# A change to a kernel

A Trainium2 kernel in Tile. Each change is traced through the code before it is run; then its result is given, and at the end why.

## The inputs

From the reference program:

~~~python
D_MODEL = 1024
BATCH = 1
SEQ = 512
DEPTH = 1
MLA_HEADS = D_MODEL // 128
QK_NOPE_DIM = 64
QK_ROPE_DIM = 32
V_HEAD_DIM = 64
Q_LORA_RANK = 3 * D_MODEL // 8
KV_LORA_RANK = D_MODEL // 4
MLA_WIDTH = MLA_HEADS * V_HEAD_DIM
CONV_CHANNELS = D_MODEL - MLA_WIDTH
CONV_WIDTH = 31
ROPE_THETA = 10000.0
Q_BLOCK = 128
N_EXPERTS = 16
CAPACITY_FACTOR = 2
D_FF_EXPERT = 2 * D_MODEL
IN_COLS = Q_LORA_RANK + KV_LORA_RANK + QK_ROPE_DIM + 2 * CONV_CHANNELS
DEEPNORM_ALPHA = (2.0 * DEPTH) ** 0.25
DEEPNORM_BETA = (8.0 * DEPTH) ** -0.25
LN_EPS = 1e-5
RMS_EPS = 1e-6
kernel_name = "hybrid_mla_conformer_ecmoe_deepnorm"
_drawn_inputs = setup_inputs
def setup_inputs(seed: int = 0) -> dict:
    key = jax.random.key(seed)
    ks = jax.random.split(key, 24)
    f32 = jnp.float32
    L = DEPTH
    def nrm(k, shape, scale):
        return jax.random.normal(k, shape, f32) * scale
    def gain(k, shape):
        return 1.0 + 0.02 * jax.random.normal(k, shape, f32)
    x = jax.random.normal(ks[0], (BATCH, SEQ, D_MODEL), f32)
    offsets = jax.random.randint(ks[1], (BATCH, 1), 0, 64, dtype=jnp.int32)
    positions = jnp.arange(SEQ, dtype=jnp.int32)[None, :] + offsets
    return {
        "x": x,
        "positions": positions,
        "emb_ln_g": gain(ks[2], (D_MODEL,)),
        "emb_ln_b": nrm(ks[3], (D_MODEL,), 0.02),
        "w_in": nrm(ks[4], (L, D_MODEL, IN_COLS), D_MODEL ** -0.5),
        "q_norm_g": gain(ks[5], (L, Q_LORA_RANK)),
        "w_qb": nrm(ks[6], (L, Q_LORA_RANK, MLA_HEADS * (QK_NOPE_DIM + QK_ROPE_DIM)), Q_LORA_RANK ** -0.5),
        "kv_norm_g": gain(ks[7], (L, KV_LORA_RANK)),
        "w_kvb": nrm(ks[8], (L, KV_LORA_RANK, MLA_HEADS * (QK_NOPE_DIM + V_HEAD_DIM)), KV_LORA_RANK ** -0.5),
        "conv_w": nrm(ks[9], (L, CONV_WIDTH, CONV_CHANNELS), CONV_WIDTH ** -0.5),
        "conv_b": nrm(ks[10], (L, CONV_CHANNELS), 0.02),
        "conv_ln_g": gain(ks[11], (L, CONV_CHANNELS)),
        "conv_ln_b": nrm(ks[12], (L, CONV_CHANNELS), 0.02),
        "w_o": nrm(ks[13], (L, MLA_WIDTH + CONV_CHANNELS, D_MODEL), D_MODEL ** -0.5 * DEEPNORM_BETA),
        "ln1_g": gain(ks[14], (L, D_MODEL)),
        "ln1_b": nrm(ks[15], (L, D_MODEL), 0.02),
        "w_router": nrm(ks[16], (L, D_MODEL, N_EXPERTS), D_MODEL ** -0.5),
        "w_gate": nrm(ks[17], (L, N_EXPERTS, D_MODEL, D_FF_EXPERT), D_MODEL ** -0.5),
        "w_up": nrm(ks[18], (L, N_EXPERTS, D_MODEL, D_FF_EXPERT), D_MODEL ** -0.5),
        "w_down": nrm(ks[19], (L, N_EXPERTS, D_FF_EXPERT, D_MODEL), D_FF_EXPERT ** -0.5 * DEEPNORM_BETA),
        "ln2_g": gain(ks[20], (L, D_MODEL)),
        "ln2_b": nrm(ks[21], (L, D_MODEL), 0.02),
    }
def setup_inputs(seed=0):
    import zlib
    import numpy as np
    out = dict(_drawn_inputs(seed))
    spreads = {}
    factors = {'q_norm_g': 8.0,
     'kv_norm_g': 8.0,
     'conv_b': 5.998,
     'conv_ln_g': 8.0,
     'conv_ln_b': 22.964,
     'ln1_g': 2.67,
     'ln1_b': 2.792,
     'ln2_g': 8.75,
     'ln2_b': 8.124}
    for name, (base, spread) in spreads.items():
        noise = np.random.default_rng([zlib.crc32(name.encode()), seed]).standard_normal(out[name].shape)
        drawn = base * np.exp(spread * noise) if base else spread * noise
        out[name] = __import__('jax').numpy.asarray(drawn.astype(out[name].dtype))
    for name, factor in factors.items():
        out[name] = (out[name] * factor).astype(out[name].dtype)
    return out
~~~

## The kernel

This version passes the check below. Parts that the changes do not touch are left out, as marked.

~~~python
from contextlib import ExitStack, contextmanager
import concourse.bass as bass
import concourse.tile as tile
from concourse import mybir
from concourse._compat import with_exitstack
F32 = mybir.dt.float32
F32R = mybir.dt.float32r
BF16 = mybir.dt.bfloat16
I32 = mybir.dt.int32
AF = mybir.ActivationFunctionType
OP = mybir.AluOpType
AX = mybir.AxisListType
D, S, TT, DC = 1024, 512, 4, 8
HEADS, NOPE, ROPE, VD = 8, 64, 32, 64
QR, KVR, CC, CW = 384, 256, 512, 31
E, CAP, FF = 16, 64, 2048
ALPHA = 2.0 ** 0.25
LN_EPS, RMS_EPS = 1e-5, 1e-6
QK_SCALE = (NOPE + ROPE) ** -0.5
MAGIC = 12582912.0
INV_2PI = 0.15915494309189535
PI_LO = 3.1415925
PREFETCH, LATE = 22, 14
IDLE = 4, 4, 7, 7, 4
TAIL = 2
RANK_AT = 0, 4
ORDER = (0, 0), (1, 0), (2, 0), (3, 0), (0, 1), (1, 1), (2, 1), (3, 1)
TAPS = ((0, 0), (0, 0), (4, 0), (4, 0))
WIN_GROUPS = (("a01", 672, 256), ("g01", 1184, 256), ("q1", 256, 256), ("q2", 512, 160), ("q0", 0, 256),
              ("a23", 928, 256), ("g23", 1440, 256))
def two_pi_parts():
    import numpy as np
    rest, parts = 2 * np.pi, []
    for bits in (8, 8, 8):
        e = int(np.floor(np.log2(rest)))
        q = 2.0 ** (e - bits + 1)
        p = float(np.floor(rest / q) * q)
        parts.append(p)
        rest -= p
    parts.append(float(np.float32(rest)))
    return parts
@with_exitstack
def layer_kernel(ctx, tc, x, positions, emb_ln_g, emb_ln_b, w_in, q_norm_g, w_qb, kv_norm_g, w_kvb,
# ... lines 44 to 46 left out
    slots = ctx.enter_context(tc.tile_pool(name="slots", bufs=1))
    keep = ctx.enter_context(tc.tile_pool(name="keep", bufs=1))
    low = [0]
    @contextmanager
    def filler(after=0):
        saved = tc.cur_priority
        low[0] = max(low[0], 100000 + after)
        tc.cur_priority = low[0]
        yield
        low[0] = tc.cur_priority
        tc.cur_priority = saved
    def slot(i, dt=F32):
        return slots.tile([128, 2048], dt, name=f"s{i}")
    def quarters(t):
        return [t[:, j * 512:(j + 1) * 512] for j in range(4)]
    def bcast(v, n):
        return bass.AP(tensor=v.tensor, offset=v.offset, ap=[[0, 128], [1, n]])
    def rows(v, n):
        return bass.AP(tensor=v.tensor, offset=v.offset, ap=[[128, n], [1, 128]])
# ... lines 66 to 68 left out
    def take_slot():
        i = n_taken[0]
        n_taken[0] += 1
        if i < len(first_ring):
            return slot(first_ring[i])
        return slot(ring[(i - len(first_ring)) % len(ring)])
    def quarter_tile(q):
        return slots.tile([128, S], F32, name=f"q{q}")
    def pair_tile(dt=F32R):
        return slots.tile([128, 2, S], dt, name="sq", bufs=2)
# ... lines 79 to 109 left out
    ident = keep.tile([128, 128], F32, name="ident")
    nc.vector.tensor_scalar(ident, jp, 0.0, None, op0=OP.is_equal)
    before = keep.tile([128, 128], BF16, name="before")
    nc.vector.tensor_scalar(before, jp, 0.0, None, op0=OP.is_gt)
    halves = keep.tile([128, 128], F32, name="halves")
# ... lines 115 to 120 left out
    ag = keep.tile([128, TT, 2], F32, name="ag")
    nc.vector.tensor_copy(ag[:, :, 1], tok_i)
    second = keep.tile([128, 1], F32, name="second")
    nc.vector.tensor_scalar(second, ag[:, 0, 1:2], 64.0, None, op0=OP.is_ge)
    idx = keep.tile([128, 1], I32, name="idx")
    ones_b = keep.tile([128, 128], BF16, name="ones_b")
    nc.vector.memset(ones_b, 1.0)
    nc.gpsimd.iota(iota_i, pattern=[[1, CAP]], base=0, channel_multiplier=0)
    iota = keep.tile([128, CAP], F32, name="iota")
    nc.vector.tensor_copy(iota, iota_i)
    gb = keep.tile([128, 4 * DC], F32, name="gb")
    half_n = keep.tile([128, 1], F32, name="half_n")
    nc.vector.memset(half_n, -0.5)
    h1 = keep.tile([128, TT, D], F32, name="h1")
    aff = keep.tile([128, TT, E], F32, name="aff")
    pos = keep.tile([128, TT, E], F32, name="pos")
    first_ring = [14, 8, 9, 11, 17, 6, 15, 16, 12, 13, 0, 1, 18, 7, 10, 2, 3, 4, 5, 19]
    ring = [r for r in first_ring if r < 18]
    def rstd_of(mv):
        nc.gpsimd.tensor_scalar(mv[:, 2:3], mv[:, 1:2], LN_EPS, None, op0=OP.add)
        nc.gpsimd.tensor_tensor(mv[:, 2:3], mv[:, 2:3], half_n, op=OP.pow)
        nc.vector.scalar_tensor_tensor(mv[:, 3:4], mv[:, 0:1], -1.0, mv[:, 2:3], op0=OP.mult, op1=OP.mult)
    def split(hi, lo, src, eng):
        nc.scalar.activation(hi, src, AF.Identity)
        eng.tensor_tensor(lo, src, hi.bitcast(F32), op=OP.subtract)
    ordered = set()
    def tensor(ins):
        if nc.tensor in ordered:
            tc.keep_in_program_order(ins)
    def vector(ins):
        if nc.vector in ordered:
            tc.keep_in_program_order(ins)
    lost = keep.tile([128, 2, TT, TT + 1], F32, name="lost")
    nc.vector.memset(lost, 0.0)
    nc.vector.tensor_scalar(lost[:, :, :, TT], ag[:, None, :, 1].to_broadcast([128, 2, TT]), 1.0 - S, None, op0=OP.add)
    def compare(e, t, here, mask):
        tensor(nc.tensor.transpose(here, aff[:, t, e:e + 1].to_broadcast([128, 128]), ident))
        for u in range(t + 1):
            vector(nc.vector.scalar_tensor_tensor(mask[:, u], here, aff[:, u, e:e + 1], ones_b if u < t else before,
                                                  op0=OP.is_le, op1=OP.mult, accum_out=lost[:, e % 2, u, t:t + 1]))
    def count(t, sums, mask):
        for u in range(t + 1):
            tensor(nc.tensor.matmul(sums[:, t:t + 1], mask[:, u], ones_b[:, :1], start=u == 0, stop=u == t))
    def rank(e, sums):
        both = keep.tile([128, TT], F32, name="both", bufs=2)
        nc.vector.reduce_sum(both, lost[:, e % 2], axis=AX.X)
        nc.vector.tensor_tensor(pos[:, :, e], sums, both, op=OP.subtract)
    def mask_tile(pool):
        return pool.tile([128, TT, 128], BF16, name="mask", bufs=4)
    def mm3(p, a, b, start, stop, **kw):
        tensor(nc.tensor.matmul(p, a[0], b[0], start=start, stop=False, **kw))
        tensor(nc.tensor.matmul(p, a[0], b[1], start=False, stop=False, **kw))
        tensor(nc.tensor.matmul(p, a[1], b[0], start=False, stop=stop, **kw))
    with ExitStack() as pre:
        tp = pre.enter_context(tc.tile_pool(name="pre", bufs=1))
        ps = pre.enter_context(tc.tile_pool(name="pre_ps", bufs=1, space=bass.MemoryType.PSUM))
        def bank(kind="pj"):
            return ps.tile([128, 512], F32, name=kind, bufs={"pj": 3, "tr": 2, "st": 1, "cn": 1, "cv": 1}[kind])
        n_tmp = [0]
        def tmp():
            n_tmp[0] += 1
            return quarter_tile(n_tmp[0] % 4)
        lat = quarters(slot(18))
        s19 = slot(19)
        G, V = nc.gpsimd, nc.vector
        xv = [h1[:, t, :] for t in range(TT)]
        for t in range(TT):
            nc.sync.dma_start(xv[t], x[0, t * 128:(t + 1) * 128, :])
        vrows = [tp.tile([n, 128], F32, name=f"vrow{i}") for i, n in enumerate((16, 17))]
        row_of = lambda r: (0, r) if r < 16 else (1, r - 16) if r < 33 else (2, r - 33)
        col = {}
        def load_rows(vectors):
            r0 = sum(n for n, _ in col.values())
            for name, v, n in vectors:
                i, r = row_of(r0)
                nc.scalar.dma_start(vrows[i][r:r + n, :], rows(v, n))
                col[name] = (n, r0)
                r0 += n
        raws = {}
        win_slots = [(6, 7), (8, 9), (10, 11), (12, 13)]
        def load_win(g):
            name, c0, n = WIN_GROUPS[g]
            raw = slot(14 + g % 2)[:, :8 * n].rearrange("p (c n) -> p c n", c=8)
            src = w_in[0, :, c0:c0 + n].rearrange("(c p) n -> p c n", p=128)
            raws[g] = raw
            return [lambda a=a: nc.sync.dma_start(raw[:, 4 * a:4 * a + 4], src[:, 4 * a:4 * a + 4]) for a in range(2)]
        win = {}
        def split_win(g, engines):
            name, c0, n = WIN_GROUPS[g]
            raw = raws.pop(g)
            hi, lo = (slot(i, F32R).rearrange("p (c n) -> p c n", c=8) for i in win_slots[g % 4])
            for j in range(2):
                win[c0 + 128 * j] = (hi, lo, 128 * j)
                for a in range(2):
                    eng = engines[2 * j + a]
                    cs, ns = slice(4 * a, 4 * a + 4), slice(128 * j, 128 * j + 128)
                    if name == "q2" and j:
                        for c in range(4 * a, 4 * a + 4):
                            kb = raw[:, c, None, 128:160].to_broadcast([128, 4, ROPE])
                            h4, l4 = (z[:, c, 128:].rearrange("p (r n) -> p r n", r=4) for z in (hi, lo))
                            nc.scalar.activation(h4, kb, AF.Identity)
                            eng.tensor_tensor(l4, kb, h4.bitcast(F32), op=OP.subtract)
                    else:
                        split(hi[:, cs, ns], lo[:, cs, ns], raw[:, cs, ns], eng)
                    yield
# ... lines 226 to 231 left out
        vcol = tp.tile([128, 65], F32, name="vcol")
        def to_columns(a, b):
            pv = bank("cn")
            nc.tensor.transpose(pv[:, :b - a], vrows[row_of(a)[0]], ident[:b - a, :b - a])
            nc.vector.tensor_copy(vcol[:, a:b], pv[:, :b - a])
        to_columns(0, 16)
        def vc(name, i):
            return vcol[:, col[name][1] + i:col[name][1] + i + 1]
        ones_f = tmp()[:, :128]
        nc.vector.memset(ones_f, 1.0)
        zeros = tp.tile([32, 1], F32, name="zeros")
        nc.vector.memset(zeros, 0.0)
        ones_r = tp.tile([128, 128], F32R, name="ones_r")
        nc.vector.tensor_copy(ones_r, ones_f)
        for t in range(TT):
            st = tp.tile([128, 2, 6], F32, name="st", bufs=2)
            for a in range(2):
                nc.vector.bn_stats(st[:, a, :], xv[t][:, a * 512:(a + 1) * 512])
            mv = tp.tile([128, 4], F32, name="mve", bufs=4)
            nc.vector.bn_aggr(mv[:, 0:2], st)
            rstd_of(mv)
            if t % 2:
                nc.vector.tensor_scalar(xv[t], xv[t], mv[:, 2:3], mv[:, 3:4], op0=OP.mult, op1=OP.add)
            else:
                nc.scalar.activation(xv[t], xv[t], AF.Identity, scale=mv[:, 2:3], bias=mv[:, 3:4])
        hhi = quarters(slot(2, F32R)) + quarters(slot(3, F32R))
        hlo = quarters(slot(4, F32R)) + quarters(slot(5, F32R))
        hT = list(zip(hhi, hlo))
        sp0, sp1 = split_win(0, [V, G, G, G]), split_win(1, [V, G, G, G])
        for sp in (sp0, sp1, sp0, sp1):
            next(sp)
        for c in range(DC):
            p = bank("tr")
            for t in range(TT):
                nc.tensor.transpose(p[:, t * 128:(t + 1) * 128], xv[t][:, c * 128:(c + 1) * 128], ident)
            nc.scalar.activation(hhi[c], p, AF.Identity, scale=vc("eg", c), bias=vc("eb", c))
            hf = tmp()
            nc.vector.tensor_scalar(hf, p, vc("eg", c), vc("eb", c), op0=OP.mult, op1=OP.add)
            nc.vector.tensor_tensor(hlo[c], hf, hhi[c].bitcast(F32), op=OP.subtract)
        for sp in (sp0, sp1, sp0, sp1):
            next(sp, None)
        def project(c0, kind="pj"):
            p = bank(kind)
            hi, lo, j = win[c0]
            for c in range(DC):
                mm3(p, (hi[:, c, j:j + 128], lo[:, c, j:j + 128]), hT[c], c == 0, c == DC - 1)
            return p
        load_rows((("qg", q_norm_g, 3), ("kg", kv_norm_g, 2), ("cb", conv_b, 4), ("cg", conv_ln_g, 4),
                   ("cbb", conv_ln_b, 4)))
        cwrow = tmp()[:CW]
        nc.scalar.dma_start(cwrow, conv_w[0])
        rr = tp.tile([128, 2], F32, name="rr")
# ... lines 284 to 287 left out
        pw = bank("cn")
        cw = tp.tile([128, 4, CW], F32, name="cw")
# ... lines 290 to 292 left out
        HP = S + CW - 1
        hp = [s19[:, j * HP:(j + 1) * HP] if j < 3 else tp.tile([128, HP], F32, name="hp") for j in range(4)]
        cva = quarters(slot(16))
# ... lines 296 to 298 left out
        def glu(j, n_act, n_pe):
            pa = project(QR + KVR + ROPE + j * 128)
            pg = project(QR + KVR + ROPE + CC + j * 128)
            sg = tmp()
            nc.scalar.activation(sg, pg, AF.Tanh, scale=0.5)
            nc.vector.scalar_tensor_tensor(hp[j][:, CW // 2:CW // 2 + S], sg, 1.0, pa, op0=OP.add, op1=OP.mult)
            src = [hp[j][:, k:k + S] for k in range(CW)]
            w = [cw[:, j, k:k + 1] for k in range(CW)]
            part = bank("cv")
            for k in range(n_act):
                if k:
                    pt = tmp()
                    nc.scalar.activation(pt, src[k], AF.Identity, scale=w[k])
                    nc.gpsimd.tensor_tensor(cva[j], cva[j], pt, op=OP.add)
                else:
                    nc.scalar.activation(cva[j], src[k], AF.Identity, scale=w[k], bias=vc("cb", j))
            with filler():
                for i in range(n_pe):
                    k = n_act + i
                    if i % 4 == 0:
                        dg = tmp()
                    d = dg[:, i % 4 * 128:(i % 4 + 1) * 128]
                    nc.gpsimd.tensor_tensor(d, ident, w[k].to_broadcast([128, 128]), op=OP.mult)
                    nc.tensor.matmul(part, d, src[k], start=i == 0, stop=i == n_pe - 1)
                last = CW - 1
                for k in range(n_act + n_pe, CW):
                    if k == 0:
                        nc.vector.tensor_scalar(part, src[k], w[k], vc("cb", j), op0=OP.mult, op1=OP.add)
                    else:
                        nc.vector.scalar_tensor_tensor(part if k < last or n_pe else cva[j], src[k], w[k],
                                                       cva[j] if k == n_act and not n_pe else part,
                                                       op0=OP.mult, op1=OP.add)
                if n_pe and n_act:
                    nc.vector.tensor_tensor(cva[j], part, cva[j], op=OP.add)
                elif n_pe:
                    nc.scalar.activation(cva[j], part, AF.Identity, bias=vc("cb", j))
        sinS, cosT = lat[2:]
        def rope_tables():
# ... lines 337 to 340 left out
            kk = tmp()
            nc.vector.tensor_scalar(kk, ang, INV_2PI, MAGIC, op0=OP.mult, op1=OP.add)
            nc.vector.tensor_scalar(kk, kk, MAGIC, None, op0=OP.subtract)
            for part in two_pi_parts():
                nc.vector.scalar_tensor_tensor(ang, kk, -part, ang, op0=OP.mult, op1=OP.add)
            nc.vector.tensor_scalar(ang, ang, PI_LO, -PI_LO, op0=OP.min, op1=OP.max)
            nc.scalar.activation(sinS, ang, AF.Sin, scale=rr[:, 1:2])
            nc.scalar.activation(cosT, ang, AF.Sin, scale=0.5)
            nc.vector.tensor_tensor(cosT, cosT, cosT, op=OP.mult)
            nc.vector.tensor_scalar(cosT, cosT, -2.0, 1.0, op0=OP.mult, op1=OP.add)
        def squares(p):
            sf = tmp()
            nc.scalar.activation(sf, p, AF.Square)
            sq = pair_tile()
            split(sq[:, 0], sq[:, 1], sf, nc.gpsimd)
            return sq
        def add_up(pst, sq, start, stop):
            nc.tensor.matmul(pst, ones_r, sq[:, 0], start=start, stop=False)
            nc.tensor.matmul(pst, ones_r, sq[:, 1], start=False, stop=stop)
        def root(p, scale, eps, rs):
            m = tmp()
            nc.vector.tensor_tensor(m.rearrange("p (t n) -> p t n", t=TT), p.rearrange("p (t n) -> p t n", t=TT),
                                    ident[:, None, :].to_broadcast([128, TT, 128]), op=OP.mult)
            nc.vector.reduce_sum(rs, m.rearrange("p (t n) -> p t n", t=TT), axis=AX.X)
            nc.gpsimd.tensor_scalar(rs, rs, scale, eps, op0=OP.mult, op1=OP.add)
            nc.gpsimd.tensor_tensor(rs, rs, half_n.to_broadcast([128, TT]), op=OP.pow)
        def root_row(p, scale, eps):
            rs = tp.tile([128, TT], F32, name="rs", bufs=2)
            root(p, scale, eps, rs)
            r = bank("cn")
            for t in range(TT):
                nc.tensor.transpose(r[:, t * 128:(t + 1) * 128], rs[:, t:t + 1].to_broadcast([128, 128]), ident)
            return r
        shuf = [(i + 16) % 32 for i in range(32)]
        def rope(p, dst):
            raw = tmp()
            nc.scalar.activation(raw, p, AF.Identity)
            sh = tmp()
            nc.vector.stream_shuffle(sh, raw, shuf)
            nc.gpsimd.tensor_tensor(raw, raw, cosT, op=OP.mult)
            nc.vector.tensor_tensor(sh, sh, sinS, op=OP.mult)
            nc.vector.tensor_tensor(sh, raw, sh, op=OP.add)
            split(dst[0], dst[1], sh, nc.gpsimd)
        def load(g):
            for ld in load_win(g):
                ld()
        def run(*gens):
            for g in gens:
                for _ in g:
                    pass
        GG = [G] * 4
        load(2)
        load(3)
        glu(0, *TAPS[0])
        rope_tables()
        run(split_win(2, GG))
        load(4)
        glu(1, *TAPS[1])
        run(split_win(3, GG))
        load(5)
        s0, s1, s17 = slot(0, F32R), slot(1, F32R), slot(17, F32R)
        cqn = list(zip(quarters(s0)[:3], quarters(s1)[:3]))
        ckvn = list(zip((quarters(s0)[3], quarters(s1)[3]), quarters(s17)[:2]))
        kraw = lat[:2]
        sqs = []
        pst = bank("st")
        for j in range(2):
            p = project(QR + j * 128)
            nc.scalar.activation(kraw[j], p, AF.Identity)
            sqs.append(squares(p))
            run(split_win(4, GG)) if j else None
        load(6)
        pk = project(QR + KVR)
        add_up(pst, sqs[0], True, False)
        add_up(pst, sqs[1], False, True)
        kpe = (quarters(s17)[3], tp.tile([128, S], F32R, name="kpe_lo"))
        rope(pk, kpe)
        run(split_win(5, GG))
        wq_raw = []
        for b in range(2):
            t = slot(15 - b)[:, :1152].rearrange("p (c n) -> p c n", c=3)
            nc.sync.dma_start(t, w_qb[0, :, b * 384:(b + 1) * 384].rearrange("(c p) n -> p c n", p=128))
            wq_raw.append(t)
        qsq = []
        pq = None
        for j in range(3):
            p = project(j * 128)
            if j == 0:
                r = root_row(pst, 1.0 / KVR, RMS_EPS)
                for i, (hi, lo) in enumerate(ckvn):
                    nc.vector.scalar_tensor_tensor(kraw[i], kraw[i], vc("kg", i), r, op0=OP.mult, op1=OP.mult)
                    split(hi, lo, kraw[i], nc.gpsimd)
                pq = bank("st")
            else:
                add_up(pq, qsq[j - 1], j == 1, False)
            nc.scalar.activation(cqn[j][0], p, AF.Identity, scale=vc("qg", j))
            nc.vector.scalar_tensor_tensor(cqn[j][1], p, vc("qg", j), cqn[j][0].bitcast(F32), op0=OP.mult, op1=OP.subtract)
            qsq.append(squares(p))
        run(split_win(6, GG))
        wkvb = slot(15).rearrange("p (c n) -> p c n", c=2)
        nc.sync.dma_start(wkvb, w_kvb[0].rearrange("(c p) n -> p c n", p=128))
        glu(2, *TAPS[2])
        add_up(pq, qsq[2], False, True)
        rq = tp.tile([128, TT], F32, name="rq")
        root(pq, 1.0 / (QR * QK_SCALE ** 2), RMS_EPS / QK_SCALE ** 2, rq)
        s12, s13 = slot(12, F32R), slot(13, F32R)
        wqn = list(zip(quarters(s12)[:3], quarters(s13)[:3]))
        wqr = [quarters(s12)[3], quarters(s13)[3], quarters(s17)[2]]
        for b in range(2):
            w4 = wq_raw[b].rearrange("p c (h f) -> p c h f", h=4)
            for c in range(3):
                hi, lo = (z[:, b * 256:(b + 1) * 256].rearrange("p (h f) -> p h f", h=4) for z in wqn[c])
                split(hi, lo, w4[:, c, :, :NOPE], nc.gpsimd)
                hi, lo = (wqr[c][:, k * 256 + b * 128:k * 256 + (b + 1) * 128].rearrange("p (h f) -> p h f", h=4)
# ... lines 455 to 463 left out
        def rotary(g):
            p = bank("cn")
            for c in range(3):
                w = tuple(wqr[c][:, k * 256 + g * 128:k * 256 + (g + 1) * 128] for k in range(2))
                mm3(p, w, cqn[c], c == 0, c == 2)
            qr[g] = pair_tile()
            rope(p, (qr[g][:, 0], qr[g][:, 1]))
# ... lines 471 to 477 left out
        zero = tp.tile([128, 1], F32, name="zero")
        nc.vector.memset(zero, 0.0)
        def copy_to(k, dst, src, r0):
            if k:
                nc.gpsimd.tensor_tensor(dst, src, zero[r0:r0 + dst.shape[0]].to_broadcast(dst.shape), op=OP.add)
            else:
                nc.scalar.activation(dst, src, AF.Identity)
        for qe, ke, qo, ko in qk:
            for k in range(2):
                copy_to(k, ke[k][64:96], kpe[k][64:96].bitcast(F32), 64)
                copy_to(k, ko[k][0:64], kpe[k][0:64].bitcast(F32), 0)
                copy_to(0, qo[k][0:32], zeros.to_broadcast([32, S]), 0)
        def heads(i, w, n, src, even, odd, kind):
            p = bank(kind)
            for c in range(n):
                mm3(p, tuple(z[:, i * 128:(i + 1) * 128] for z in w[c]), src[c], c == 0, c == n - 1)
            split(even[0][0:64], even[1][0:64], p[0:64], nc.vector)
            split(odd[0][64:128], odd[1][64:128], p[64:128], nc.vector)
        def keys(i, kind="cn"):
            qe, ke, qo, ko = qk[i % 2]
            heads(i, wkn, 2, ckvn, ke, ko, kind)
        def queries(i, kind="cn"):
            qe, ke, qo, ko = qk[i % 2]
            heads(i, wqn, 3, cqn, qe, qo, kind)
            for n, dst in ((2 * (i % 2), [z[64:96] for z in qe]), (2 * (i % 2) + 1, [z[32:64] for z in qo])):
                for k in range(2):
                    copy_to(k, dst[k], qr[i // 2][32 * n:32 * n + 32, k, :].bitcast(F32), 32 * n)
# ... lines 505 to 513 left out
        def load_wo(half, q, r):
            t = slot(r)
            if half == 0:
                nc.sync.dma_start(t.rearrange("p (c n) -> p c n", c=2),
                                  w_o[0, q * 256:q * 256 + 256, :].rearrange("(c p) n -> p c n", p=128))
            else:
                nc.sync.dma_start(t.rearrange("p (c n) -> p c n", c=4),
                                  w_o[0, 512:, q * 512:q * 512 + 512].rearrange("(c p) n -> p c n", p=128))
            return t.rearrange("p (c n) -> p c n", c=2)
        def split_wo(half, q, raw, pair, engines):
            hi, lo = (slot(i, F32R).rearrange("p (c n) -> p c n", c=2) for i in pair)
            for c in range(2):
                for a in range(2):
                    cs = slice(a * 512, (a + 1) * 512)
                    split(hi[:, c, cs], lo[:, c, cs], raw[:, c, cs], engines[2 * c + a])
            for c in range(2):
                for n in range(2):
                    i = (2 * q + c, n) if half == 0 else (4 + 2 * c + n, q)
                    wo[i] = tuple(z[:, c, n * 512:(n + 1) * 512] for z in (hi, lo))
        vrows.append(tp.tile([32, 128], F32, name="vrow0"))
        load_rows((("g1", ln1_g, 8), ("b1", ln1_b, 8), ("g2", ln2_g, 8), ("b2", ln2_b, 8)))
        to_columns(33, 65)
        nc.vector.tensor_copy(gb, vcol[:, 33:65])
        wr = tp.tile([128, DC, E], F32, name="wr")
        nc.scalar.dma_start(wr, w_router[0].rearrange("(c p) n -> p c n", p=128))
        pw = bank("cn")
        for c in range(DC):
            nc.tensor.matmul(pw[:, :E], gb[:, DC + c:DC + c + 1].to_broadcast([128, 128]), wr[:, c, :],
                             start=c == 0, stop=c == DC - 1)
        wr_b = tp.tile([128, E], F32, name="wr_b")
        nc.vector.tensor_copy(wr_b, pw[:, :E])
        nc.vector.tensor_tensor(wr, wr, gb[:, :DC, None].to_broadcast([128, DC, E]), op=OP.mult)
        ones_f = tmp()[:, :128]
        nc.vector.memset(ones_f, 1.0)
        pw = bank("cn")
        for c in range(DC):
            nc.tensor.matmul(pw[:, :E], ones_f, wr[:, c, :], start=c == 0, stop=c == DC - 1)
        nc.vector.scalar_tensor_tensor(wr, pw[:, None, :E].to_broadcast([128, DC, E]), -1.0 / D, wr,
                                       op0=OP.mult, op1=OP.add)
        emb_gb = [[sinS, cosT], lat[:2]]
        for a, v in enumerate((emb_ln_g, emb_ln_b)):
            for half in range(2):
                nc.sync.dma_start(emb_gb[a][half], bcast(v[half * 512:(half + 1) * 512], 512))
        def residual(t, half):
            cs = slice(half * 512, (half + 1) * 512)
            for a, op in enumerate((OP.mult, OP.add)):
                tc.keep_in_program_order(
                    nc.gpsimd.tensor_tensor(xv[t][:, cs], xv[t][:, cs], emb_gb[a][half], op=op))
        grp = list(zip(quarters(slot(7, F32R)), quarters(slot(10, F32R))))
        rinv = tp.tile([128, TT, HEADS], F32, name="rinv")
        pT, po, sc = {}, {}, {}
        pr_ring = quarters(slot(11))
        def scores(i, t):
# ... lines 567 to 572 left out
            for s in range(2):
                h = 2 * i + s
                m = tp.tile([128, 1], F32, name="mx", bufs=4)
# ... lines 576 to 581 left out
        def transpose_p(i, t):
            if t % 2 == 0:
                pT[i, t // 2] = slot(8 + t // 2).rearrange("p (s a n) -> p s a n", s=2, a=4)
            for s in range(2):
                pr = sc[i, t][s]
                pt = bank("tr")
                for k in range(TT):
                    nc.tensor.transpose(pt[:, k * 128:(k + 1) * 128], pr[:, k * 128:(k + 1) * 128], ident)
                dst = pT[i, t // 2][:, s, :, (t % 2) * 128:(t % 2 + 1) * 128]
                src = pt.rearrange("p (a n) -> p a n", a=4)
                nc.scalar.activation(dst, src, AF.Identity)
            nc.vector.reciprocal(rinv[:, t, 2 * i:2 * i + 2], rinv[:, t, 2 * i:2 * i + 2])
        def p_v(i, a):
            if a == 0:
                po[i] = bank("st")
            for k in range(TT):
                for s in range(2):
                    h = 2 * i + s
                    nc.tensor.matmul(po[i][s * 64:(s + 1) * 64, a * 256:(a + 1) * 256], vt[k][:, h * VD:(h + 1) * VD],
                                     pT[i, a][:, s, k, :], start=k == 0, stop=k == TT - 1)
        def finish(i):
            pr_b = bank("tr")
            for t in range(TT):
                for s in range(2):
                    h = 2 * i + s
                    nc.tensor.matmul(pr_b[s * 64:(s + 1) * 64, t * 128:(t + 1) * 128],
                                     rinv[:, t, h:h + 1].to_broadcast([128, 64]), ident, start=True, stop=True)
            rb = tmp()
            nc.scalar.activation(rb, pr_b, AF.Identity)
            of = tmp()
            nc.vector.tensor_tensor(of, po[i], rb, op=OP.mult)
            split(grp[i][0], grp[i][1], of, nc.gpsimd)
        def channel_sum(src):
            p = bank("cn")
            sqs = []
            for j in range(4):
                sq = pair_tile()
                split(sq[:, 0], sq[:, 1], src(j), nc.gpsimd)
                add_up(p, sq, j == 0, j == 3)
            return p
        def conv_mean():
            return channel_sum(lambda j: cva[j])
        def conv_norm(pm):
            def centred(j):
                nc.vector.scalar_tensor_tensor(cva[j], pm, -1.0 / CC, cva[j], op0=OP.mult, op1=OP.add)
                sq = lat[j % 2]
                nc.scalar.activation(sq, cva[j], AF.Square)
                return sq
            return channel_sum(centred)
        def conv_out(pvv):
            cr = root_row(pvv, 1.0 / CC, LN_EPS)
            cg_hi = quarters(slot(19, F32R))
            cg_lo = [z[:, a] for z in (pair_tile(), pair_tile()) for a in range(2)]
            for j in range(4):
                nc.vector.tensor_tensor(cva[j], cva[j], cr, op=OP.mult)
                sf = lat[j % 2]
                nc.scalar.activation(sf, cva[j], AF.Silu, scale=vc("cg", j), bias=vc("cbb", j))
                split(cg_hi[j], cg_lo[j], sf, nc.gpsimd)
                grp.append((cg_hi[j], cg_lo[j]))
        def at(n):
            if n == 9:
                raws["A"] = load_wo(0, 0, 6), load_wo(0, 1, 15)
            if n == 11:
                split_wo(0, 0, raws["A"][0], (12, 13), [G] * 4)
            if n == 13:
                split_wo(0, 1, raws["A"][1], (0, 1), [G] * 4)
                raws["B"] = load_wo(1, 0, 6), load_wo(1, 1, 15)
            if 1 <= n < 9:
                residual((n - 1) // 2, (n - 1) % 2)
# ... lines 651 to 670 left out
        st1 = [tp.tile([128, 2, 6], F32, name="st1", bufs=4) for _ in range(TT)]
# ... lines 672 to 684 left out
        def take(steps, n=5):
            for _ in range(n):
                next(steps, None)
# ... lines 688 to 690 left out
        pm = conv_mean()
# ... lines 692 to 701 left out
        def turn(t, q):
            seg = xv[t][:, q * 512:(q + 1) * 512]
            p = bank("tr")
            for c in range(4):
                tensor(nc.tensor.transpose(p[:, c * 128:(c + 1) * 128], seg[:, c * 128:(c + 1) * 128], ident))
            hTt[t, q] = tmp()
            nc.scalar.activation(hTt[t, q], p, AF.Identity)
        def moments(t):
            mvs[t] = mv = tp.tile([128, 4], F32, name="mv1", bufs=4)
            nc.vector.bn_aggr(mv[:, 0:2], st1[t])
            rstd_of(mv)
        sums, firsts = bank("cn"), [bank("cv"), bank("st")]
        def first_counts(e):
            return firsts[e][:, 256:256 + TT]
        def logits(t, q):
            return sums[:, (2 * t + q) * E:(2 * t + q + 1) * E]
        def route(t, q):
            for c in range(4 * q, 4 * q + 4):
                tensor(nc.tensor.matmul(logits(t, q), hTt[t, q][:, (c % 4) * 128:(c % 4 + 1) * 128], wr[:, c, :],
                                        start=c % 4 == 0, stop=c % 4 == 3))
        def affinity(t):
            lg = tp.tile([128, 2, E], F32, name="lg", bufs=2)
# ... lines 724 to 727 left out
            sm = tp.tile([128, 4], F32, name="sm", bufs=2)
            vector(nc.vector.reduce_max(sm[:, 0:1], lg, axis=AX.X, negate=True))
            ex = tp.tile([128, E], F32, name="ex", bufs=2)
# ... lines 731 to 734 left out
        def normalise(t):
            tc.keep_in_program_order(
                nc.scalar.activation(xv[t], xv[t], AF.Identity, scale=mvs[t][:, 2:3], bias=mvs[t][:, 3:4]))
        masks = {}
        def begin_ranks(t, e):
            masks[t, e] = mask_tile(tp)
            compare(e, t, firsts[e][:, t % 2 * 128:(t % 2 + 1) * 128], masks[t, e])
        def end_ranks(t):
            for e in range(2):
                count(t, first_counts(e), masks.pop((t, e)))
        def idle(i):
            p = bank()
            for _ in range(IDLE[i]):
                tensor(nc.tensor.matmul(p[:, :128], ident, ident, start=True, stop=True))
# ... lines 749 to 797 left out
    wk = ctx.enter_context(tc.tile_pool(name="work", bufs=2))
    ps = ctx.enter_context(tc.tile_pool(name="moe_ps", bufs=1, space=bass.MemoryType.PSUM))
    def spread(dst, c0, scale):
        for q in range(2):
            p = ps.tile([128, 512], F32, name="sg", bufs=2)
            for c in range(4):
                cc = c0 + 4 * q + c
                nc.tensor.transpose(p[:, c * 128:(c + 1) * 128], gb[:, cc:cc + 1].to_broadcast([128, 128]), ident)
            nc.scalar.activation(dst[:, q * 512:(q + 1) * 512], p, AF.Identity, scale=scale)
    def start_acc():
        tiles = [slot(18), slot(19)]
        gb_t = take_slot()
        gb_l = [gb_t[:, a * D:(a + 1) * D] for a in range(2)]
        for a in range(2):
            spread(gb_l[a], a * DC, ALPHA)
        for t in range(TT):
            acc.append(tiles[t // 2][:, t % 2 * D:(t % 2 + 1) * D])
            for a, op in enumerate((OP.mult, OP.add)):
                eng = nc.gpsimd if t == 0 else nc.vector
                eng.tensor_tensor(acc[t], acc[t] if a else h1[:, t, :], gb_l[a], op=op)
    def gather(pair):
        oh = wk.tile([128, TT, 2 * CAP], F32, name="oh", bufs=1)
        xg = wk.tile([128, DC, 2 * CAP], F32, name="xg", bufs=1)
# ... lines 821 to 825 left out
        for c0 in range(0, DC, width):
            p = ps.tile([128, 512], F32, name="sg", bufs=2)
# ... lines 828 to 836 left out
        for s in range(1 if pair == E // 2 - 1 else 2):
            gate = wk.tile([128, TT, 2, CAP], F32, name="gate", bufs=1)
            ab = aff[:, :, 2 * pair + s, None, None].to_broadcast([128, TT, 2, CAP])
            nc.gpsimd.tensor_tensor(gate, oh4[:, :, s, None, :].to_broadcast([128, TT, 2, CAP]), ab, op=OP.mult)
            p = ps.tile([128, 512], F32, name="sg", bufs=2)
# ... lines 842 to 846 left out
    def scatter(y, g, e):
        for t in range(TT):
            pp = []
            for hf in range(2):
                p = ps.tile([128, 512], F32, name="sg", bufs=2)
                nc.tensor.matmul(p, g[hf * 64:(hf + 1) * 64, t * 128:(t + 1) * 128], y[hf * 64:(hf + 1) * 64, :],
                                 start=True, stop=True)
                pp.append(p)
            for hf in range(2):
                a = acc[t][:, hf * 512:(hf + 1) * 512]
                nc.vector.tensor_tensor(a, pp[hf], a, op=OP.add)
    def last_rows():
        nc.vector.tensor_copy(ag[:, :, 0], aff[:, :, E - 1])
        p = ps.tile([128, 512], F32, name="sg", bufs=2)
        for hf in range(2):
            for t in range(TT):
                nc.tensor.matmul(p[hf * 64:(hf + 1) * 64, :2], hot[E // 2 - 1][:, t, CAP:], ag[:, t],
                                 start=t == 0, stop=t == TT - 1)
        gi = wk.tile([128, 2], F32, name="gi", bufs=1)
        nc.vector.tensor_copy(gi, p[:, :2])
        nc.vector.scalar_tensor_tensor(idx, gi[:, 1:2], 2.0, second, op0=OP.mult, op1=OP.add)
        return gi[:, 0:1]
    def norm_rows():
        for t in range(TT):
# ... lines 871 to 873 left out
            mv = wk.tile([128, 4], F32, name="mv2", bufs=4)
# ... lines 875 to 888 left out
    for e in range(E):
# ... lines 890 to 894 left out
        for k in range(2):
            p = ps.tile([128, 2, 512], F32, name=f"gu{k}")
            for c in range(DC):
                if e == 0 and k == 0:
                    xg = next(nxt)
                if c == RANK_AT[1] and k == RANK_AT[0] and e + 2 < E:
                    pr = ps.tile([128, 512], F32, name="tr")
# ... lines 902 to 928 left out
        py = ps.tile([128, 512], F32, name="py")
# ... lines 930 to 942 left out
        for b in range(2):
            p = ps.tile([128, 512], F32, name="tr")
# ... lines 945 to 950 left out
        if last:
# ... lines 952 to 960 left out
            st2 = [wk.tile([128, 2, 6], F32, name="st2", bufs=4) for _ in range(TT)]
            norm_rows()
            eps2 = keep.tile([128, 1], F32, name="eps2")
            nc.vector.memset(eps2, LN_EPS)
            warm = keep.tile([128, 1], F32, name="warm")
# ... lines 966 to 983 left out
    mv = wk.tile([128, 5], F32, name="mvr", bufs=1)
    nc.vector.bn_aggr(mv[:, 0:2], st2[0][:, 0, :])
    pm = ps.tile([128, 512], F32, name="tr")
# ... lines 987 to 998 left out
_INS = ["x", "positions", "emb_ln_g", "emb_ln_b", "w_in", "q_norm_g", "w_qb", "kv_norm_g", "w_kvb",
        "conv_w", "conv_b", "conv_ln_g", "conv_ln_b", "w_o", "ln1_g", "ln1_b", "w_router",
        "w_gate", "w_up", "w_down", "ln2_g", "ln2_b"]
def _rope_rows():
    import numpy as np
    half = ROPE // 2
    inv = (np.float32(10000.0) ** (-np.arange(half, dtype=np.float32) / np.float32(half))).astype(np.float32)
    p = np.arange(128)
    return np.stack([inv[p % half], np.where(p % ROPE < half, -1.0, 1.0)], axis=1).astype(np.float32)
def kernel(**inputs):
# ... lines 1009 to 1013 left out
    for name in _INS + ["rope_rows"]:
        a = np.ascontiguousarray(_rope_rows() if name == "rope_rows" else inputs[name])
        arrays[f"in_{name}_dram"] = a
        args.append(nc.dram_tensor(f"in_{name}_dram", a.shape, mybir.dt.from_np(a.dtype), kind="ExternalInput").ap())
    args.append(nc.dram_tensor("out_0_dram", (1, S, D), F32, kind="ExternalOutput").ap())
# ... lines 1019 to 1023 left out
~~~

## The check

Each version is built for the chip and then run in the instruction-level simulator with its race detector on. The run must end, and the outputs must be finite and agree with the reference within bounds. A version can fail by a data race, a semaphore race, a deadlock, NaN or inf, wrong values, a read of memory that it has not written, or a refusal by the build. The simulator fills memory that was never written with NaN and refuses most reads of bytes that still belong to an earlier tile. Tile gives a tile its slot at its first write; tiles of one tag take their slots in the order in which the code first writes them, while other ready work may be reordered; a deadlock over slots is found when the kernel is built.

## Change 1, to the kernel above

~~~diff
--- before.py
+++ after.py
@@ -23,6 +23,10 @@
 PREFETCH, LATE = 22, 14
 IDLE = 4, 4, 7, 7, 4
 TAIL = 2
+PIN = lambda nc: (nc.vector, nc.gpsimd)
+W0 = W1 = (0, 0, 0, 0)
+NSP = 0
+CL = 0
 RANK_AT = 0, 4
 ORDER = (0, 0), (1, 0), (2, 0), (3, 0), (0, 1), (1, 1), (2, 1), (3, 1)
 TAPS = ((0, 0), (0, 0), (4, 0), (4, 0))
@@ -136,20 +140,23 @@
     pos = keep.tile([128, TT, E], F32, name="pos")
     first_ring = [14, 8, 9, 11, 17, 6, 15, 16, 12, 13, 0, 1, 18, 7, 10, 2, 3, 4, 5, 19]
     ring = [r for r in first_ring if r < 18]
+    ordered = set()
+    def pin(engine, ins):
+        if engine in ordered:
+            tc.keep_in_program_order(ins)
+    def tensor(ins):
+        pin(nc.tensor, ins)
+    def vector(ins):
+        pin(nc.vector, ins)
+    def scalar(ins):
+        pin(nc.scalar, ins)
     def rstd_of(mv):
         nc.gpsimd.tensor_scalar(mv[:, 2:3], mv[:, 1:2], LN_EPS, None, op0=OP.add)
         nc.gpsimd.tensor_tensor(mv[:, 2:3], mv[:, 2:3], half_n, op=OP.pow)
-        nc.vector.scalar_tensor_tensor(mv[:, 3:4], mv[:, 0:1], -1.0, mv[:, 2:3], op0=OP.mult, op1=OP.mult)
+        vector(nc.vector.scalar_tensor_tensor(mv[:, 3:4], mv[:, 0:1], -1.0, mv[:, 2:3], op0=OP.mult, op1=OP.mult))
     def split(hi, lo, src, eng):
-        nc.scalar.activation(hi, src, AF.Identity)
-        eng.tensor_tensor(lo, src, hi.bitcast(F32), op=OP.subtract)
-    ordered = set()
-    def tensor(ins):
-        if nc.tensor in ordered:
-            tc.keep_in_program_order(ins)
-    def vector(ins):
-        if nc.vector in ordered:
-            tc.keep_in_program_order(ins)
+        scalar(nc.scalar.activation(hi, src, AF.Identity))
+        pin(eng, eng.tensor_tensor(lo, src, hi.bitcast(F32), op=OP.subtract))
     lost = keep.tile([128, 2, TT, TT + 1], F32, name="lost")
     nc.vector.memset(lost, 0.0)
     nc.vector.tensor_scalar(lost[:, :, :, TT], ag[:, None, :, 1].to_broadcast([128, 2, TT]), 1.0 - S, None, op0=OP.add)
@@ -183,6 +190,7 @@
         lat = quarters(slot(18))
         s19 = slot(19)
         G, V = nc.gpsimd, nc.vector
+        CADD = G
         xv = [h1[:, t, :] for t in range(TT)]
         for t in range(TT):
             nc.sync.dma_start(xv[t], x[0, t * 128:(t + 1) * 128, :])
@@ -243,33 +251,51 @@
         nc.vector.memset(zeros, 0.0)
         ones_r = tp.tile([128, 128], F32R, name="ones_r")
         nc.vector.tensor_copy(ones_r, ones_f)
-        for t in range(TT):
-            st = tp.tile([128, 2, 6], F32, name="st", bufs=2)
-            for a in range(2):
-                nc.vector.bn_stats(st[:, a, :], xv[t][:, a * 512:(a + 1) * 512])
-            mv = tp.tile([128, 4], F32, name="mve", bufs=4)
-            nc.vector.bn_aggr(mv[:, 0:2], st)
-            rstd_of(mv)
-            if t % 2:
-                nc.vector.tensor_scalar(xv[t], xv[t], mv[:, 2:3], mv[:, 3:4], op0=OP.mult, op1=OP.add)
-            else:
-                nc.scalar.activation(xv[t], xv[t], AF.Identity, scale=mv[:, 2:3], bias=mv[:, 3:4])
+        def run(*gens):
+            for g in gens:
+                for _ in g:
+                    pass
         hhi = quarters(slot(2, F32R)) + quarters(slot(3, F32R))
         hlo = quarters(slot(4, F32R)) + quarters(slot(5, F32R))
         hT = list(zip(hhi, hlo))
-        sp0, sp1 = split_win(0, [V, G, G, G]), split_win(1, [V, G, G, G])
-        for sp in (sp0, sp1, sp0, sp1):
+        sp0, sp1 = split_win(0, [V if i else G for i in W0]), split_win(1, [V if i else G for i in W1])
+        mve = [tp.tile([128, 4], F32, name="mve", bufs=4) for _ in range(TT)]
+        def xhat(t):
+            mv = mve[t]
+            vector(nc.vector.scalar_tensor_tensor(mv[:, 3:4], mv[:, 0:1], -1.0, mv[:, 2:3], op0=OP.mult, op1=OP.mult))
+            if t % 2:
+                vector(nc.vector.tensor_scalar(xv[t], xv[t], mv[:, 2:3], mv[:, 3:4], op0=OP.mult, op1=OP.add))
+            else:
+                scalar(nc.scalar.activation(xv[t], xv[t], AF.Identity, scale=mv[:, 2:3], bias=mv[:, 3:4]))
+        ordered.update(PIN(nc))
+        for t in range(TT):
+            st = tp.tile([128, 2, 6], F32, name="st", bufs=2)
+            mv = mve[t]
+            for a in range(2):
+                vector(nc.vector.bn_stats(st[:, a, :], xv[t][:, a * 512:(a + 1) * 512]))
+                if a == 0 and t > 1:
+                    xhat(t - 2)
+            vector(nc.vector.bn_aggr(mv[:, 0:2], st))
+            pin(G, nc.gpsimd.tensor_scalar(mv[:, 2:3], mv[:, 1:2], LN_EPS, None, op0=OP.add))
+            pin(G, nc.gpsimd.tensor_tensor(mv[:, 2:3], mv[:, 2:3], half_n, op=OP.pow))
+        xhat(2)
+        for sp in (sp0, sp1, sp0, sp1)[:NSP]:
+            next(sp)
+        xhat(3)
+        for sp in (sp0, sp1, sp0, sp1)[NSP:]:
             next(sp)
         for c in range(DC):
             p = bank("tr")
             for t in range(TT):
                 nc.tensor.transpose(p[:, t * 128:(t + 1) * 128], xv[t][:, c * 128:(c + 1) * 128], ident)
-            nc.scalar.activation(hhi[c], p, AF.Identity, scale=vc("eg", c), bias=vc("eb", c))
+            scalar(nc.scalar.activation(hhi[c], p, AF.Identity, scale=vc("eg", c), bias=vc("eb", c)))
             hf = tmp()
-            nc.vector.tensor_scalar(hf, p, vc("eg", c), vc("eb", c), op0=OP.mult, op1=OP.add)
-            nc.vector.tensor_tensor(hlo[c], hf, hhi[c].bitcast(F32), op=OP.subtract)
-        for sp in (sp0, sp1, sp0, sp1):
-            next(sp, None)
+            vector(nc.vector.tensor_scalar(hf, p, vc("eg", c), vc("eb", c), op0=OP.mult, op1=OP.add))
+            vector(nc.vector.tensor_tensor(hlo[c], hf, hhi[c].bitcast(F32), op=OP.subtract))
+        if CL:
+            ordered.clear()
+        run(sp0, sp1)
+        ordered.clear()
         def project(c0, kind="pj"):
             p = bank(kind)
             hi, lo, j = win[c0]
@@ -348,15 +374,17 @@
             nc.scalar.activation(cosT, ang, AF.Sin, scale=0.5)
             nc.vector.tensor_tensor(cosT, cosT, cosT, op=OP.mult)
             nc.vector.tensor_scalar(cosT, cosT, -2.0, 1.0, op0=OP.mult, op1=OP.add)
-        def squares(p):
+        def squares(p, total=None):
             sf = tmp()
             nc.scalar.activation(sf, p, AF.Square)
+            if total is not None:
+                nc.gpsimd.tensor_tensor(sf, total, sf, op=OP.add)
+            return sf
+        def add_up(pst, total):
             sq = pair_tile()
-            split(sq[:, 0], sq[:, 1], sf, nc.gpsimd)
-            return sq
-        def add_up(pst, sq, start, stop):
-            nc.tensor.matmul(pst, ones_r, sq[:, 0], start=start, stop=False)
-            nc.tensor.matmul(pst, ones_r, sq[:, 1], start=False, stop=stop)
+            split(sq[:, 0], sq[:, 1], total, nc.gpsimd)
+            for i in range(2):
+                nc.tensor.matmul(pst, ones_r, sq[:, i], start=i == 0, stop=i == 1)
         def root(p, scale, eps, rs):
             m = tmp()
             nc.vector.tensor_tensor(m.rearrange("p (t n) -> p t n", t=TT), p.rearrange("p (t n) -> p t n", t=TT),
@@ -384,10 +412,6 @@
         def load(g):
             for ld in load_win(g):
                 ld()
-        def run(*gens):
-            for g in gens:
-                for _ in g:
-                    pass
         GG = [G] * 4
         load(2)
         load(3)
@@ -402,17 +426,16 @@
         cqn = list(zip(quarters(s0)[:3], quarters(s1)[:3]))
         ckvn = list(zip((quarters(s0)[3], quarters(s1)[3]), quarters(s17)[:2]))
         kraw = lat[:2]
-        sqs = []
+        sq = None
         pst = bank("st")
         for j in range(2):
             p = project(QR + j * 128)
             nc.scalar.activation(kraw[j], p, AF.Identity)
-            sqs.append(squares(p))
+            sq = squares(p, sq)
             run(split_win(4, GG)) if j else None
         load(6)
         pk = project(QR + KVR)
-        add_up(pst, sqs[0], True, False)
-        add_up(pst, sqs[1], False, True)
+        add_up(pst, sq)
         kpe = (quarters(s17)[3], tp.tile([128, S], F32R, name="kpe_lo"))
         rope(pk, kpe)
         run(split_win(5, GG))
@@ -421,8 +444,7 @@
             t = slot(15 - b)[:, :1152].rearrange("p (c n) -> p c n", c=3)
             nc.sync.dma_start(t, w_qb[0, :, b * 384:(b + 1) * 384].rearrange("(c p) n -> p c n", p=128))
             wq_raw.append(t)
-        qsq = []
-        pq = None
+        sq = None
         for j in range(3):
             p = project(j * 128)
             if j == 0:
@@ -430,17 +452,15 @@
                 for i, (hi, lo) in enumerate(ckvn):
                     nc.vector.scalar_tensor_tensor(kraw[i], kraw[i], vc("kg", i), r, op0=OP.mult, op1=OP.mult)
                     split(hi, lo, kraw[i], nc.gpsimd)
-                pq = bank("st")
-            else:
-                add_up(pq, qsq[j - 1], j == 1, False)
             nc.scalar.activation(cqn[j][0], p, AF.Identity, scale=vc("qg", j))
             nc.vector.scalar_tensor_tensor(cqn[j][1], p, vc("qg", j), cqn[j][0].bitcast(F32), op0=OP.mult, op1=OP.subtract)
-            qsq.append(squares(p))
+            sq = squares(p, sq)
         run(split_win(6, GG))
         wkvb = slot(15).rearrange("p (c n) -> p c n", c=2)
         nc.sync.dma_start(wkvb, w_kvb[0].rearrange("(c p) n -> p c n", p=128))
         glu(2, *TAPS[2])
-        add_up(pq, qsq[2], False, True)
+        pq = bank("st")
+        add_up(pq, sq)
         rq = tp.tile([128, TT], F32, name="rq")
         root(pq, 1.0 / (QR * QK_SCALE ** 2), RMS_EPS / QK_SCALE ** 2, rq)
         s12, s13 = slot(12, F32R), slot(13, F32R)
@@ -534,20 +554,19 @@
         load_rows((("g1", ln1_g, 8), ("b1", ln1_b, 8), ("g2", ln2_g, 8), ("b2", ln2_b, 8)))
         to_columns(33, 65)
         nc.vector.tensor_copy(gb, vcol[:, 33:65])
-        wr = tp.tile([128, DC, E], F32, name="wr")
-        nc.scalar.dma_start(wr, w_router[0].rearrange("(c p) n -> p c n", p=128))
-        pw = bank("cn")
-        for c in range(DC):
-            nc.tensor.matmul(pw[:, :E], gb[:, DC + c:DC + c + 1].to_broadcast([128, 128]), wr[:, c, :],
-                             start=c == 0, stop=c == DC - 1)
-        wr_b = tp.tile([128, E], F32, name="wr_b")
-        nc.vector.tensor_copy(wr_b, pw[:, :E])
-        nc.vector.tensor_tensor(wr, wr, gb[:, :DC, None].to_broadcast([128, DC, E]), op=OP.mult)
+        wr2 = tp.tile([128, DC, 2, E], F32, name="wr2")
+        nc.scalar.dma_start(wr2[:, :, 1], w_router[0].rearrange("(c p) n -> p c n", p=128))
+        for a in range(2):
+            nc.vector.tensor_tensor(wr2[:, :, a], wr2[:, :, 1], gb[:, a * DC:(a + 1) * DC, None].to_broadcast([128, DC, E]),
+                                    op=OP.mult)
         ones_f = tmp()[:, :128]
         nc.vector.memset(ones_f, 1.0)
         pw = bank("cn")
         for c in range(DC):
-            nc.tensor.matmul(pw[:, :E], ones_f, wr[:, c, :], start=c == 0, stop=c == DC - 1)
+            nc.tensor.matmul(pw[:, :2 * E], ones_f, wr2[:, c].rearrange("p a e -> p (a e)"), start=c == 0, stop=c == DC - 1)
+        wr_b = tp.tile([128, E], F32, name="wr_b")
+        nc.vector.tensor_copy(wr_b, pw[:, E:2 * E])
+        wr = wr2[:, :, 0]
         nc.vector.scalar_tensor_tensor(wr, pw[:, None, :E].to_broadcast([128, DC, E]), -1.0 / D, wr,
                                        op0=OP.mult, op1=OP.add)
         emb_gb = [[sinS, cosT], lat[:2]]
@@ -611,23 +630,25 @@
             of = tmp()
             nc.vector.tensor_tensor(of, po[i], rb, op=OP.mult)
             split(grp[i][0], grp[i][1], of, nc.gpsimd)
-        def channel_sum(src):
+        def conv_mean():
+            total = lat[0]
+            for j in range(1, 4):
+                nc.gpsimd.tensor_tensor(total, total if j > 1 else cva[0], cva[j], op=OP.add)
             p = bank("cn")
-            sqs = []
+            add_up(p, total)
+            return p
+        def conv_norm(pm):
+            sq = None
             for j in range(4):
-                sq = pair_tile()
-                split(sq[:, 0], sq[:, 1], src(j), nc.gpsimd)
-                add_up(p, sq, j == 0, j == 3)
+                nc.vector.scalar_tensor_tensor(cva[j], pm, -1.0 / CC, cva[j], op0=OP.mult, op1=OP.add)
+                sf = lat[j % 2]
+                nc.scalar.activation(sf, cva[j], AF.Square)
+                if j:
+                    CADD.tensor_tensor(sf, sq, sf, op=OP.add)
+                sq = sf
+            p = bank("cn")
+            add_up(p, sq)
             return p
-        def conv_mean():
-            return channel_sum(lambda j: cva[j])
-        def conv_norm(pm):
-            def centred(j):
-                nc.vector.scalar_tensor_tensor(cva[j], pm, -1.0 / CC, cva[j], op0=OP.mult, op1=OP.add)
-                sq = lat[j % 2]
-                nc.scalar.activation(sq, cva[j], AF.Square)
-                return sq
-            return channel_sum(centred)
         def conv_out(pvv):
             cr = root_row(pvv, 1.0 / CC, LN_EPS)
             cg_hi = quarters(slot(19, F32R))
~~~

### Trace

1. The hunks, in order.
- Constants: `PIN` = vector and gpsimd, `W0 = W1 = (0,0,0,0)`, `NSP = 0`, `CL = 0`.
- `pin`/`tensor`/`vector`/`scalar` move up; `rstd_of` and `split` now pin when the engine is in `ordered`.
- `CADD = G`.
- Embedding norm: `mve` (bufs=4) made up front, `xhat` delayed by two tiles, window splits all on GpSimd, `run` moved up, `ordered` filled then cleared.
- `squares` returns a running total in a `tmp()` tile (tags q0..q3, bufs=1); `add_up` splits it into a `pair_tile` ("sq", bufs=2) and runs one two-matmul group.
- KV squares: total carried to `add_up(pst, sq)`, bank "st".
- Q squares: total carried across `glu(2)`; `pq = bank("st")` moves after it.
- Router: `wr2` [128,8,2,16], one matmul group into `pw[:, :32]`, bank "cn".
- `conv_mean`/`conv_norm` sum in `lat[0]`, `lat[1]` on GpSimd.

2. Embedding norm. `xhat(t - 2)` fires at t=2 and t=3, giving tiles 0 and 1; `xhat(2)` and `xhat(3)` follow, so each tile is normalised once. `xhat(t)` reads `mv[:, 0:1]` from `bn_aggr` and `mv[:, 2:3]` from the pinned pow of trip t, both earlier in code. Four `mve` tiles fill four slots and are first written in order 0..3. `st` of trip t reuses the slot of trip t-2, last read by `bn_aggr` of t-2, earlier on the same queue.

3. Generators. Each `split_win` yields four times. `[:0]` runs none, `[0:]` runs two steps of each, `run(sp0, sp1)` drains the other two; `win` gets both j entries before `project`. Do the pins form a cycle? They chain vector and GpSimd instructions in code order, and every data dependence in this block points backwards in code: the GpSimd subtract needs the unpinned scalar `hi`, and the vector `hlo` write needs `hhi[c]`. Slots 2 to 9 are written first here. The lines between the window definitions and `vcol` are left out. `ordered.clear()` ends pinning before `project`.

4. Lifetime of a `tmp()` tile. `tmp` does `n_tmp[0] += 1` and `quarter_tile(n_tmp[0] % 4)`, in `slots` with `bufs=1`. So call n+4 takes the tag of call n and can be written only after every reader of call n has finished. Formerly `sf` was split at once inside `squares`. It now lives until the next `squares` or `add_up`, so the calls in between have to be counted.

5. KV path. j=0 takes call a, j=1 takes a+1 and reads a; the tags differ. `split_win`, `load` and `project` call no `tmp()`. `add_up(pst, sq)` reads a+1 before `rope` takes a+2 and a+3. The group has `start=i == 0, stop=i == 1` on a fresh "st" bank, and the total is released in time.

6. Q path. `root` in `root_row` takes a+4, then the squares take a+5, a+6, a+7 = b, the last two each reading the one before. Tile b holds the total, and its last reader is `split(sq[:, 0], sq[:, 1], total, nc.gpsimd)` in `add_up(pq, sq)`, written after `glu(2, *TAPS[2])`.

7. `glu(2, 4, 0)`: `n_act` = 4, `n_pe` = 0. `sg = tmp()` is b+1. k=0 takes none; `pt = tmp()` at k=1, 2, 3 takes b+2, b+3, b+4. Call b+4 has the tag of b. So `nc.scalar.activation(pt, src[3], ...)` needs the slot that the total still holds, and it waits for a reader that stands later in code. The old code had no such overlap, since `qsq[2]` was already in a pair tile.

8. Does the late reader wait, in turn, on anything behind `pt` of k=3? The scheduler may move ready work ahead, so this decides between a reorder and a cycle. The split's readers of b are a scalar Identity into `sq[:, 0]` and a GpSimd subtract into `sq[:, 1]`. They need the total, finished at j=2 of the Q loop, and a free "sq" slot. The previous pair tile is the one in `add_up(pst, sq)`; `rope(pk, kpe)` writes `kpe`, not a pair tile. With bufs=2 the other slot is free, and the one from `add_up(pst)` is released by its two matmuls, which need nothing from `glu(2)`. `ordered` is empty, so `scalar(...)` and `pin(eng, ...)` add no order edge. The "st" bank of `pq` gates only the matmuls, which read `sq`, not b; `pst` is released by `root`. First-write order within the tag is b, then b+4, which the schedule split-then-`pt` respects. So the split is ready while `pt` waits for its slot, it runs first, releases b, and `pt` proceeds. What waits behind `pt`: the `cva[2]` add, the vector taps, and call b+8 on the same tag. `root(pq)` takes b+5, the tag of `sg`, released by the `hp[2]` write. None of these feeds the split, so no cycle closes. Scalar and GpSimd queues are FIFO at run time, but in the scheduled order.

9. Arithmetic. Summing squares over chunks per partition, then over partitions with `ones_r`, gives the same column sums; the fp32 adds change rounding only. GpSimd operands `sf`, `total`, `lat`, `cva` are all SBUF; the PSUM read `p` stays on ScalarE, as the Trainium skill page "PSUM — Partial Sum Buffer" bars GpSimd from PSUM.

10. Router. The DMA fills `wr2[:, :, 1]`. a=0 writes half 0 = w·g1 from half 1; a=1 then overwrites half 1 in place with w·b1, after a=0 has read it. `gb[:, 0:8]` is g1 and `gb[:, 8:16]` is b1 by the `load_rows` order. `rearrange("p a e -> p (a e)")` is 32 contiguous floats. `pw[:, E:2E]` = Σ b1·w equals the old `wr_b`; `pw[:, :E]` = Σ g1·w feeds the centring as before. `route` reads `wr[:, c, :]`, 16 contiguous floats. Growth is 512 bytes a partition; the total cannot be formed from the printed lines.

11. `conv_mean` newly writes `lat[0]`, which held `emb_gb[1][0]`. Its readers, `residual` for n = 1..8, run from the left-out stream; `grp` and `st1` lie before `pm = conv_mean()` in the file, and the calls of `at` are not printed. The total is cva0+cva1, +cva2, +cva3, written before `add_up` reads it. `conv_norm`: j=0 lat0; j=1 lat1 = lat0 + lat1; j=2 overwrites lat0 after that read, then adds lat1; j=3 overwrites lat1, adds lat0. All four squares reach `add_up`. Each call now uses one pair tile instead of four.

12. Weighing. No printed line gives a certain fault. The riskiest new access is the total b held across `pt = tmp()` at k=3 of `glu(2)`. It is closed by `add_up(pq, sq)`, whose split depends on nothing in `glu(2)` and is unpinned after `ordered.clear()`. A slot deadlock at build remains the main alternative, then the `lat[0]` write against unprinted lines. The forecast is a pass.

Verdict before the run: it passes the check (chance of passing: 66 in 100).

### Result

The version passed the check.

## Why change 1 passed

A near version read memory that it had not written, or went out of bounds:

~~~text
RuntimeError: Attempt to read data for sbuf tensor s6_165 (id: 43) accessed memory that's uninitialized
~~~

From that version to this one:

~~~diff
--- before.py
+++ after.py
@@ -24,9 +24,8 @@
 IDLE = 4, 4, 7, 7, 4
 TAIL = 2
-PIN = lambda nc: (nc.gpsimd,)
+PIN = lambda nc: (nc.vector, nc.gpsimd)
 W0 = W1 = (0, 0, 0, 0)
-SPC = ()
 NSP = 0
-CL = 1
+CL = 0
 RANK_AT = 0, 4
 ORDER = (0, 0), (1, 0), (2, 0), (3, 0), (0, 1), (1, 1), (2, 1), (3, 1)
@@ -253,4 +252,8 @@
         ones_r = tp.tile([128, 128], F32R, name="ones_r")
         nc.vector.tensor_copy(ones_r, ones_f)
+        def run(*gens):
+            for g in gens:
+                for _ in g:
+                    pass
         hhi = quarters(slot(2, F32R)) + quarters(slot(3, F32R))
         hlo = quarters(slot(4, F32R)) + quarters(slot(5, F32R))
@@ -277,8 +280,8 @@
             pin(G, nc.gpsimd.tensor_tensor(mv[:, 2:3], mv[:, 2:3], half_n, op=OP.pow))
         xhat(2)
-        for sp in (sp0, sp1)[:NSP]:
+        for sp in (sp0, sp1, sp0, sp1)[:NSP]:
             next(sp)
         xhat(3)
-        for sp in (sp0, sp1)[NSP:]:
+        for sp in (sp0, sp1, sp0, sp1)[NSP:]:
             next(sp)
         for c in range(DC):
@@ -290,11 +293,7 @@
             vector(nc.vector.tensor_scalar(hf, p, vc("eg", c), vc("eb", c), op0=OP.mult, op1=OP.add))
             vector(nc.vector.tensor_tensor(hlo[c], hf, hhi[c].bitcast(F32), op=OP.subtract))
-            if c in SPC:
-                for sp in (sp0, sp1):
-                    next(sp)
         if CL:
             ordered.clear()
-        for sp in (sp0, sp1, sp0, sp1):
-            next(sp, None)
+        run(sp0, sp1)
         ordered.clear()
         def project(c0, kind="pj"):
@@ -414,8 +413,4 @@
             for ld in load_win(g):
                 ld()
-        def run(*gens):
-            for g in gens:
-                for _ in g:
-                    pass
         GG = [G] * 4
         load(2)
~~~

The weight splits are generators, so an instruction exists only if its step is driven. `split_win` yields four times (j = 0, 1 by a = 0, 1); each step writes `hi[:, cs, ns]` and `lo[:, cs, ns]`. This rule comes from the code.

With `NSP = 0`, `(sp0, sp1, sp0, sp1)[NSP:]` gives each generator two steps and `run(sp0, sp1)` drains the other two.

The near version looped over `(sp0, sp1)[NSP:]` (one step each), added none through `SPC = ()`, and ended with two `next(sp, None)` each: three of four. Step j=1, a=1 was never emitted, so chunks 4 to 7, columns 128 to 255, stayed unwritten. The original kernel has the same closing loop, but after two steps each. `win[800]` is entered at the third step, so the lookup still succeeds. Window 0 has `hi` in slot 6 (`win_slots[0]` is `(6, 7)`), which matches `s6_165`. The refused read is likely the first `mm3` matmul at c=4 of `pa` in `glu(1)`.

The other tight place is the Q total in a `tmp()` tile, whose tag returns at `pt`, k=3, of `glu(2)`. The split in `add_up(pq, sq)` needs nothing from `glu(2)` and is unpinned after `ordered.clear()`, so it can be scheduled first and free the slot. A run on the chip: not run.

The trace in hindsight. Steps 3 and 8 decided it. Step 3 counted two steps plus the drain by `run(sp0, sp1)`, the line the near version lacked; step 8 showed that the slot shared by calls b and b+4 closes no cycle. Two details are false, and neither touches the verdict: step 1 says that `pin` and `scalar` move up, but both are new; step 11 names `residual` for n = 1..8 as the readers of `lat[0]`, but only the odd n (half 0) read `emb_gb[1][0]`, and the even n read `lat[1]`. The result settles both doubts of step 12 for this check: the build found no slot deadlock, and the `lat[0]` write in `conv_mean` gave no race and no wrong values. Step 3 (loads of windows 0 and 1), step 10 (space total) and step 11 (calls of `at`) rested on left-out lines, and each said so.

To carry over. When a change moves the `next` calls of a generator that emits instructions, count the steps driven against the yields, and check that every slice is written before its first read. When a value starts to live longer in a rotating one-slot tag, count the calls up to its last reader and check that this reader does not depend on the tile that reuses the tag.
